# Attention and down-projection rescheduling: per-unit score issue for the stick-breaking layer, memory scores staged in SBUF, PSUM copies of down weights, moved Pool splits

A Trainium2 kernel in raw Bass, reviewed for correctness before it was run.

## The reference

~~~python
import jax, jax.numpy as jnp
from jax import lax
import numpy as np
D_MODEL = 1024
BATCH = 1
SEQ = 512
DEPTH = 2
DEC_BATCH = 1
DEC_SEQ = 64
PAST_LEN = 512
CHUNK = 64
Q_BLOCK = 128
HEAD_DIM = 64
N_HEADS = (3 * D_MODEL // 4) // HEAD_DIM
MIX_WIDTH = N_HEADS * HEAD_DIM
MEM_WIDTH = D_MODEL // 4
N_MEM_HEADS = MEM_WIDTH // HEAD_DIM
N_MEM = 256
D_FF = -(-8 * D_MODEL // (3 * 256)) * 256
N_FOX = (DEPTH + 1) // 2
N_SB = DEPTH // 2
FOX_IN = 3 * MIX_WIDTH + N_HEADS + MEM_WIDTH
SB_IN = 3 * MIX_WIDTH + MEM_WIDTH
EPS = 1e-6
SCALE = HEAD_DIM ** -0.5
kernel_name = "fox_stickbreak_memory_streaming_step"
def rmsnorm(x, g):
    xf = x.astype(jnp.float32)
    y = xf * lax.rsqrt(jnp.mean(xf * xf, axis=-1, keepdims=True) + EPS)
    return (y * g.astype(jnp.float32)).astype(x.dtype)
def to_blocks(a):
    b, t = a.shape[:2]
    return jnp.moveaxis(a.reshape((b, t // Q_BLOCK, Q_BLOCK) + a.shape[2:]), 1, 0)
def from_blocks(a):
    a = jnp.moveaxis(a, 0, 1)
    return a.reshape((a.shape[0], a.shape[1] * a.shape[2]) + a.shape[3:])
def fox_block(q, k, v, cq, ck, qpos, kpos):
    s = jnp.einsum('bqhd,bkhd->bhqk', q.astype(jnp.float32), k.astype(jnp.float32)) * SCALE
    s = s + jnp.transpose(cq, (0, 2, 1))[..., :, None] - jnp.transpose(ck, (0, 2, 1))[..., None, :]
    mask = kpos[None, :] <= qpos[:, None]
    p = jax.nn.softmax(jnp.where(mask, s, -jnp.inf), axis=-1)
    return jnp.einsum('bhqk,bkhd->bqhd', p.astype(v.dtype), v)
def sb_block(q, k, v, qpos, kpos):
    z = jnp.einsum('bqhd,bkhd->bhqk', q.astype(jnp.float32), k.astype(jnp.float32)) * SCALE
    mask = kpos[None, :] < qpos[:, None]
    u = jnp.where(mask, jax.nn.log_sigmoid(-z), 0.0)
    rest = lax.cumsum(u, axis=3, reverse=True) - u
    a = jnp.where(mask, jnp.exp(jax.nn.log_sigmoid(z) + rest), 0.0)
    return jnp.einsum('bhqk,bkhd->bqhd', a.astype(v.dtype), v)
def mem_attend(qm, mk, mv):
    s = jnp.einsum('bqhd,bmhd->bhqm', qm.astype(jnp.float32), mk.astype(jnp.float32)) * SCALE
    p = jax.nn.softmax(s, axis=-1)
    return jnp.einsum('bhqm,bmhd->bqhd', p.astype(mv.dtype), mv)
def heads(a, n):
    b, t = a.shape[:2]
    return a.reshape(b, t, n, HEAD_DIM)
def fox_mixer(hn, w_in, b_f, past):
    proj = hn @ w_in
    q, k, v, fg, qm = jnp.split(proj, [MIX_WIDTH, 2 * MIX_WIDTH, 3 * MIX_WIDTH, 3 * MIX_WIDTH + N_HEADS], axis=-1)
    q, k, v = heads(q, N_HEADS), heads(k, N_HEADS), heads(v, N_HEADS)
    logf = jax.nn.log_sigmoid((fg + b_f).astype(jnp.float32))
    t = hn.shape[1]
    if past is None:
        c = jnp.cumsum(logf, axis=1)
        pos = jnp.arange(t)
        def body(a):
            qb, cb, pb = a
            return fox_block(qb, k, v, cb, c, pb, pos)
        o = from_blocks(lax.map(body, (to_blocks(q), to_blocks(c), pos.reshape(-1, Q_BLOCK))))
    else:
        pk, pv, plf = past
        p_len = pk.shape[1]
        k_all = jnp.concatenate([pk.astype(k.dtype), k], axis=1)
        v_all = jnp.concatenate([pv.astype(v.dtype), v], axis=1)
        c_all = jnp.cumsum(jnp.concatenate([plf.astype(jnp.float32), logf], axis=1), axis=1)
        o = fox_block(q, k_all, v_all, c_all[:, p_len:], c_all, p_len + jnp.arange(t), jnp.arange(p_len + t))
    return o, heads(qm, N_MEM_HEADS), (k, v, logf)
def sb_mixer(hn, w_in, past):
    proj = hn @ w_in
    q, k, v, qm = jnp.split(proj, [MIX_WIDTH, 2 * MIX_WIDTH, 3 * MIX_WIDTH], axis=-1)
    q, k, v = heads(q, N_HEADS), heads(k, N_HEADS), heads(v, N_HEADS)
    t = hn.shape[1]
    if past is None:
        pos = jnp.arange(t)
        def body(a):
            qb, pb = a
            return sb_block(qb, k, v, pb, pos)
        o = from_blocks(lax.map(body, (to_blocks(q), pos.reshape(-1, Q_BLOCK))))
    else:
        pk, pv = past
        p_len = pk.shape[1]
        k_all = jnp.concatenate([pk.astype(k.dtype), k], axis=1)
        v_all = jnp.concatenate([pv.astype(v.dtype), v], axis=1)
        o = sb_block(q, k_all, v_all, p_len + jnp.arange(t), jnp.arange(p_len + t))
    return o, heads(qm, N_MEM_HEADS), (k, v)
def finish_layer(x, o_mix, qm, mk, mv, w_out, g_ffn, w_gate_up, w_down):
    b, t = x.shape[:2]
    o_mem = mem_attend(qm, mk, mv)
    o = jnp.concatenate([o_mix.reshape(b, t, MIX_WIDTH), o_mem.reshape(b, t, MEM_WIDTH)], axis=-1)
    x = x + o @ w_out
    gate, up = jnp.split(rmsnorm(x, g_ffn) @ w_gate_up, 2, axis=-1)
    return x + (jax.nn.silu(gate) * up) @ w_down
def setup_inputs(seed: int = 0) -> dict:
    key = jax.random.key(seed)
    ks = jax.random.split(key, 24)
    nrm = lambda k, shape, s=1.0: jax.random.normal(k, shape, jnp.float32) * s
    return {
        "x_prompt": nrm(ks[0], (BATCH, SEQ, D_MODEL)),
        "x_sample": nrm(ks[1], (DEC_BATCH, DEC_SEQ, D_MODEL)),
        "mem_prompt": nrm(ks[2], (BATCH, N_MEM, D_MODEL)),
        "cache_fox_k": nrm(ks[3], (N_FOX, DEC_BATCH, PAST_LEN, N_HEADS, HEAD_DIM)),
        "cache_fox_v": nrm(ks[4], (N_FOX, DEC_BATCH, PAST_LEN, N_HEADS, HEAD_DIM)),
        "cache_fox_logf": jax.nn.log_sigmoid(2.0 + nrm(ks[5], (N_FOX, DEC_BATCH, PAST_LEN, N_HEADS))),
        "cache_sb_k": nrm(ks[6], (N_SB, DEC_BATCH, PAST_LEN, N_HEADS, HEAD_DIM)),
        "cache_sb_v": nrm(ks[7], (N_SB, DEC_BATCH, PAST_LEN, N_HEADS, HEAD_DIM)),
        "cache_mem_k": nrm(ks[8], (DEPTH, DEC_BATCH, N_MEM, N_MEM_HEADS, HEAD_DIM)),
        "cache_mem_v": nrm(ks[9], (DEPTH, DEC_BATCH, N_MEM, N_MEM_HEADS, HEAD_DIM)),
        "g_mix": 1.0 + nrm(ks[10], (DEPTH, D_MODEL), 0.02),
        "w_in_fox": nrm(ks[11], (N_FOX, D_MODEL, FOX_IN), D_MODEL ** -0.5),
        "b_f": 2.0 + nrm(ks[12], (N_FOX, N_HEADS), 0.5),
        "w_in_sb": nrm(ks[13], (N_SB, D_MODEL, SB_IN), D_MODEL ** -0.5),
        "g_mem": 1.0 + nrm(ks[14], (DEPTH, D_MODEL), 0.02),
        "w_mem_kv": nrm(ks[15], (DEPTH, D_MODEL, 2 * MEM_WIDTH), D_MODEL ** -0.5),
        "w_out": nrm(ks[16], (DEPTH, MIX_WIDTH + MEM_WIDTH, D_MODEL), (MIX_WIDTH + MEM_WIDTH) ** -0.5),
        "g_ffn": 1.0 + nrm(ks[17], (DEPTH, D_MODEL), 0.02),
        "w_gate_up": nrm(ks[18], (DEPTH, D_MODEL, 2 * D_FF), D_MODEL ** -0.5),
        "w_down": nrm(ks[19], (DEPTH, D_FF, D_MODEL), D_FF ** -0.5),
        "g_final": 1.0 + nrm(ks[20], (D_MODEL,), 0.02),
    }
def reference(x_prompt, x_sample, mem_prompt, cache_fox_k, cache_fox_v, cache_fox_logf, cache_sb_k, cache_sb_v,
              cache_mem_k, cache_mem_v, g_mix, w_in_fox, b_f, w_in_sb, g_mem, w_mem_kv, w_out, g_ffn,
              w_gate_up, w_down, g_final):
    xp, xs = x_prompt, x_sample
    fk_p, fv_p, fl_p, sk_p, sv_p, mk_p_l, mv_p_l = [], [], [], [], [], [], []
    fk_s, fv_s, fl_s, sk_s, sv_s = [], [], [], [], []
    for i in range(DEPTH):
        j = i // 2
        mkv = rmsnorm(mem_prompt, g_mem[i]) @ w_mem_kv[i]
        mk_p, mv_p = jnp.split(mkv, 2, axis=-1)
        mk_p, mv_p = heads(mk_p, N_MEM_HEADS), heads(mv_p, N_MEM_HEADS)
        mk_p_l.append(mk_p)
        mv_p_l.append(mv_p)
        hp = rmsnorm(xp, g_mix[i])
        hs = rmsnorm(xs, g_mix[i])
        if i % 2 == 0:
            op, qmp, (k, v, lf) = fox_mixer(hp, w_in_fox[j], b_f[j], None)
            os_, qms, (k2, v2, lf2) = fox_mixer(hs, w_in_fox[j], b_f[j],
                                                (cache_fox_k[j], cache_fox_v[j], cache_fox_logf[j]))
            fk_p.append(k); fv_p.append(v); fl_p.append(lf)
            fk_s.append(k2); fv_s.append(v2); fl_s.append(lf2)
        else:
            op, qmp, (k, v) = sb_mixer(hp, w_in_sb[j], None)
            os_, qms, (k2, v2) = sb_mixer(hs, w_in_sb[j], (cache_sb_k[j], cache_sb_v[j]))
            sk_p.append(k); sv_p.append(v)
            sk_s.append(k2); sv_s.append(v2)
        xp = finish_layer(xp, op, qmp, mk_p, mv_p, w_out[i], g_ffn[i], w_gate_up[i], w_down[i])
        xs = finish_layer(xs, os_, qms, cache_mem_k[i].astype(xs.dtype), cache_mem_v[i].astype(xs.dtype),
                          w_out[i], g_ffn[i], w_gate_up[i], w_down[i])
    y_prompt = rmsnorm(xp, g_final)
    y_sample = rmsnorm(xs, g_final)
    return (y_prompt, y_sample,
            jnp.stack(fk_p), jnp.stack(fv_p), jnp.stack(fl_p), jnp.stack(sk_p), jnp.stack(sv_p),
            jnp.stack(mk_p_l), jnp.stack(mv_p_l),
            jnp.stack(fk_s), jnp.stack(fv_s), jnp.stack(fl_s), jnp.stack(sk_s), jnp.stack(sv_s))
_drawn_inputs = setup_inputs
def setup_inputs(seed=0):
    import zlib
    import numpy as np
    out = dict(_drawn_inputs(seed))
    spreads = {}
    factors = {'g_mem': 2.76, 'g_ffn': 2.871, 'g_final': 8.632, 'cache_sb_k': 8.0, 'cache_sb_v': 3.172}
    for name, (base, spread) in spreads.items():
        noise = np.random.default_rng([zlib.crc32(name.encode()), seed]).standard_normal(out[name].shape)
        drawn = base * np.exp(spread * noise) if base else spread * noise
        out[name] = __import__('jax').numpy.asarray(drawn.astype(out[name].dtype))
    for name, factor in factors.items():
        out[name] = (out[name] * factor).astype(out[name].dtype)
    return out
~~~

## The kernel before

This version passed the check below.

Parts that the change does not touch are left out, as marked.

~~~python
from contextlib import ExitStack
import concourse.bass as bass
import concourse.mybir as mybir
import numpy as np
from concourse.alu_op_type import AluOpType as ALU
F32 = mybir.dt.float32
F32R = mybir.dt.float32r
BF16 = mybir.dt.bfloat16
ACT = mybir.ActivationFunctionType
AX = mybir.AxisListType.X
P = 128
D_MODEL = 1024
SEQ = 512
DEC = 64
PAST = 512
DEPTH = 2
HD = 64
HEADS = 12
N_MEM = 256
MEM_HEADS = 4
D_FF = 2816
EPS = 1e-6
SCALE = HD ** -0.5
BIG = 1e30
TOK = DEC + SEQ
HALF = TOK // 2
KT = D_MODEL // P
FT = D_FF // P
PAIRS = HEADS // 2
MEM_PAIRS = MEM_HEADS // 2
QT = SEQ // P
MB = N_MEM // P
KEYS_S = PAST + DEC
SLAB = KT * P
IN_TILES = 2 + 3 * PAIRS
OUT_TILES = KT
GU_TILES = 2 * FT
CHUNKS = (6, 8, 8)
CHUNK0 = (0, 6, 14)
OUT_PAIRS = KT // 2
PRODUCTS = 7
CHUNK_PRODUCTS = OUT_PAIRS * PRODUCTS
LAYER_PRODUCTS = len(CHUNKS) * CHUNK_PRODUCTS
RING = 3
QCOLS = 4 * P
MKV_TILES = 4
MKV_SLABS = DEPTH * MKV_TILES
LAYER_TILES = IN_TILES + OUT_TILES + GU_TILES
LAYER_SLABS = IN_TILES + OUT_TILES + GU_TILES
ATTNS = MEM_PAIRS + PAIRS
UNITS = 2 * QT + 1
C_ID, C_MEAN, C_FOX, C_FOXS, C_SBN, C_SBNS, C_END = 0, 128, 256, 384, 448, 576, 640
SPARE = range(2, MKV_SLABS)
X_BESIDE = ((), (), (0, 1), (2,), (3,), (4,), (5,), (6, 7))
POOL_OUT = (0, 3)
# ... lines 56 to 58 left out
def build(nc, x_t, mem_t, w_mkv, w_in, w_f, w_out, w_gu, w_dn, gains, b_f, ck, cv, clf, cmk, cmv,
# ... lines 60 to 62 left out
    def sb(name, shape, dt=F32, stack=ctx):
        return stack.enter_context(nc.sbuf_tensor(name, shape, dt))
# ... lines 65 to 70 left out
    cst = sb("cst", [P, C_END])
    gain = sb("gain", [P, 7 * KT])
    mk = sb("mk", [P, DEPTH, MEM_PAIRS, N_MEM])
    mv = sb("mv", [P, DEPTH, MEM_PAIRS, MB * P])
    rstd = sb("rstd", [P, TOK])
    sumsq = sb("sumsq", [P, TOK])
    work_a = sb("work_a", [P, 2, TOK])
    work_b = sb("work_b", [P, 2, TOK])
    work_c = sb("work_c", [P, 2, TOK])
    ident_b = sb("ident_b", [P, P], BF16)
    mask_b = sb("mask_b", [P, 2, P + DEC], BF16)
    eps = sb("eps", [P, 1])
    least = sb("least", [P, 2])
    total = sb("total", [P, 2])
    inv = sb("inv", [P, 2])
    at = lambda name, shape, dt=F32: sb(name, shape, dt, region)
    qb = at("qb", [P, 2, TOK])
    q = [qb[:, i, :] for i in range(2)]
    qs = [at(f"qs{i}", [P, 2 * DEC]) for i in range(2)]
    kb = [at(f"kb{i}", [P, PAST + TOK]) for i in range(2)]
    vcs = at("vcs", [P, 2, QT, P])
    vs = at("vs", [P, 2, QT, P])
    vc, v = ([t[:, i] for i in range(2)] for t in (vcs, vs))
    vn = [at(f"vn{i}", [P, P]) for i in range(2)]
    vf_z = at("vf_z", [P, DEC + TOK])
# ... lines 96 to 131 left out
    psum = lambda name, shape: ctx.enter_context(nc.psum_tensor(name, shape, F32))
# ... lines 133 to 136 left out
    sem = lambda name: ctx.enter_context(nc.semaphore(name))
# ... lines 138 to 204 left out
    cum_dram = nc.dram_tensor("cum_dram", (HEADS, PAST + TOK), F32).ap()
# ... lines 206 to 211 left out
    def layer_slab(layer):
        return MKV_SLABS + layer * LAYER_SLABS
    def gu_slab(layer):
        return layer_slab(layer) + IN_TILES + OUT_TILES
    def layer_tile(layer):
        return MKV_SLABS + layer * LAYER_TILES
    LAYER_USE = [2, 8 + ATTNS * UNITS, 12 + 2 * ATTNS * UNITS]
    def attn_use(layer, a):
        return LAYER_USE[layer] + (4 if layer == 0 else 2) + a * UNITS
    MEM_ROUNDS = 2 * QT + 1
    PAIR_ROUNDS = 1 + 2 * QT + 2
    LAYER_ROUNDS = MEM_PAIRS * MEM_ROUNDS + PAIRS * PAIR_ROUNDS
    class Call:
        def __init__(self, layer, half, par, mem=False, tiles=(), spread=(0,) * UNITS, fill=0):
            self.layer, self.par, self.mem = layer, par, mem
            self.a = a = half * 2 + par
# ... lines 228 to 249 left out
        def sample_out(self):
            return score[:, 0, 0:P] if self.last else out_ps[:, 0:P]
        def buf(self, u):
            return (self.par + u) % 2
        def used(self, u):
            return self.use + (u + 1)
        def parts(self, u):
            w = self.width(u)
            if w > 512:
                return [(score[:, self.buf(u), 0:PAST], slice(0, PAST)), (out_ps[:, 0:DEC], slice(PAST, w))]
            return [(score[:, self.buf(u), 0:w], slice(0, w))]
        def width(self, u):
            if u == 2 * QT:
                return N_MEM if self.mem else KEYS_S
            return N_MEM if self.mem else (u // 2 + 1) * P
        def turned_round(self, u):
            return self.round + (u if self.mem else u + 1)
    def calls(eng, layer, call):
        def pair(half, par, t, fill=0):
            return Call(layer, half, par, False, [(t + c, "qkv"[c]) for c in range(3)],
                        (1, 3, 3, 3, 2, 3, 2, 3, 4), fill)
        mem0 = Call(layer, 0, 0, True, [(2, "k")], (1,) * 8 + (0,))
        mem1 = Call(layer, 0, 1, True, [(3, "q"), (4, "v")], (2,) * 7 + (1, 1))
        pair0 = pair(1, 0, 5)
        last = Call(layer, ATTNS // 2 - 1, 1, False, [(IN_TILES, "o"), (IN_TILES + 1, "o")],
                    (0, 1, 2, 1, 1, 0, 0, 1, 1) + (1,) * 7)
        call(mem0, None, mem1)
        call(mem1, mem0, pair0)
        call(pair0, mem1, pair(1, 1, 8))
        for i in range((PAIRS - 2) // 2):
            odd, even = pair(i + 1, 1, 8, i), pair(i + 2, 0, 11, i)
            call(odd, pair(i + 1, 0, 5, i), even)
            call(even, odd, pair(i + 2, 1, 14, i))
        call(last, pair(ATTNS // 2 - 1, 0, 5), None)
    def f_tile(j):
        chunk = max(c for c in range(len(CHUNKS)) if CHUNK0[c] <= j)
        i, odd = divmod(j - CHUNK0[chunk], 2)
        return CHUNK0[chunk] + odd * (CHUNKS[chunk] // 2) + i
    def tail(layer, chunk):
        return (layer * len(CHUNKS) + chunk) * 5
    TAIL = ((5, 4), (3, 2), (6, 5), (4, 3), (7, 6))
    def d_pair(layer, chunk, m):
        return (layer * len(CHUNKS) + chunk) * OUT_PAIRS + m
    def d_weight(pair, r):
        return (d_raw[:, 0, :], d_sum[:, 0, :], d_sum[:, 1, :], d_raw[:, 3 - pair % 2, :],
                d_sum[:, 0, :], d_sum[:, 1, :], d_raw[:, 2 + pair % 2, :])[r]
    F_OF = (0, 1, 4, 2, 5, 3, 6)
    ADD_TO = ((0, 0), (1, 1), (0, 1), (0, 0), (1, 1), (0, 1), (1, 0))
    def d_bank(pair, r):
        if r % 2 == 0:
            return score[:, pair % 2, 0:HALF]
        return turned[:, 0:HALF] if r == 3 else out_ps[:, 0:HALF]
    block = ctx.enter_context(nc.Block())
    @block.sync
    def _(sp):
        def slab(s, par, src, cols=SLAB):
            if isinstance(s, int) and s in SPARE:
                sp.dma_start(raw(s, par), src).then_inc(spare_in[s - 2], 16)
                return
            at_least(sp, wlo_made, s - 7 if isinstance(s, int) and s < 10 else s - 1)
            sp.dma_start(w_raw[:, par, 0:cols], src).then_inc(w_arrived[par], 16)
        def cache(layer, half, par, mem):
            c = Call(layer, half, par, mem)
            at_least(sp, out_ready, 0 if layer == 0 and mem else c.out - (2 if mem else 3))
            if mem:
                sp.dma_start(kb[par][:, 0:N_MEM], cmk[layer, par]).then_inc(cache_in[par], 16)
                sp.dma_start(vc[par][:, 0:MB, :], cmv[layer, par].rearrange("p (j c) -> p j c", j=MB)) \
                    .then_inc(cache_in[par], 16)
# ... lines 318 to 320 left out
            if layer == 0:
                sp.wait_ge(cum_out, 16)
                for hd in range(2):
# ... lines 324 to 326 left out
                    sp.dma_start(ckbs[par][hd * HD:(hd + 1) * HD, :],
                                 row[:, 0:KEYS_S].to_broadcast([HD, KEYS_S])).then_inc(cum_in[par], 16)
            sp.wait_ge(out_ready, c.out - 2)
            sp.dma_start(vc[par][:, :, :], cv[layer, bass.ds(c.pair, 1)].rearrange("a p (j c) -> (a p) j c", j=QT)) \
# ... lines 331 to 423 left out
    def _(pool):
# ... lines 425 to 456 left out
        for layer in range(DEPTH):
# ... lines 458 to 476 left out
            def sums(chunk, m):
# ... lines 478 to 480 left out
                def first():
                    if pair:
                        pool.wait_ge(dlo_made, (pair - 1) * PRODUCTS + 5)
                    pool.wait_ge(d_in[0], 16 * (pair + 1))
                    pool.wait_ge(d_in[1 + pair % 2], 16 * (pair + 1))
                    pool.tensor_tensor(one, a21, a22, ALU.add).then_inc(sums_made, 1)
                def second():
                    if pair:
                        pool.wait_ge(dlo_made, (pair - 1) * PRODUCTS + 6)
                    pool.wait_ge(sums_made, pair * 4 + 1)
                    pool.tensor_tensor(two, one, a11, ALU.subtract).then_inc(sums_made, 1)
                def third():
                    pool.wait_ge(dlo_made, pair * PRODUCTS + 2)
                    pool.wait_ge(sums_made, pair * 4 + 2)
                    pool.tensor_tensor(one, a11, a21, ALU.subtract).then_inc(sums_made, 1)
                def fourth():
                    pool.wait_ge(dlo_made, pair * PRODUCTS + 3)
                    pool.wait_ge(d_in[2 - pair % 2], 16 * (pair + 1))
                    pool.tensor_tensor(two, a12, two, ALU.subtract).then_inc(sums_made, 1)
                return first, second, third, fourth
            for chunk, count in enumerate(CHUNKS):
                ahead = 2 * (CHUNK0[chunk] + count)
                nxt = [t for t in range(ahead, ahead + 2) if t < GU_TILES or layer < DEPTH - 1]
                first, second, third, fourth = sums(chunk, 0)
                for t in range(2 * CHUNK0[chunk] + 2, ahead):
                    if t == ahead - 1:
                        first()
                        second()
                    low(gu_slab(layer) + t, t % 2)
                third()
                fourth()
                for m in range(1, OUT_PAIRS):
                    for made in sums(chunk, m):
                        made()
                    for t in nxt[m - 1:m]:
                        low(gu_slab(layer) + t, t % 2)
                    if chunk == len(CHUNKS) - 1:
                        for n in range(2 * m - 2, 2 * m):
                            add_square(2 * layer + 2, n)
            for n in range(KT - 2, KT):
                if n < KT - 1 or layer < DEPTH - 1:
                    add_square(2 * layer + 2, n)
        for k in POOL_OUT:
            pool.wait_ge(rstd_made, 2 * DEPTH + 2)
            pool.wait_ge(x_gained, POOL_OUT.index(k) + 1)
            pool.tensor_tensor(x[:, k, :], x[:, k, :], rstd[:, :], ALU.mult).then_inc(y_made_pool, 1)
    @block.tensor
    def _(pe):
        def passes(par, k, hi, lo, tpar, first, last):
            width = hi.shape[-1]
            cuts = ((0, HALF), (HALF, TOK)) if width == TOK else ((0, width),)
            parts = ((w_hi, hi), (w_hi, lo), (w_lo, hi))
# ... lines 533 to 537 left out
        def begin(s, t):
            pe.wait_ge(wlo_made, s + 1)
            at_least(pe, acc_free, t - 1)
        def product(s, t, par, tpar, hi, lo, kts=KT, k0=0, first=True, last=True, before=None):
            begin(s, t)
            for k in range(kts):
# ... lines 544 to 547 left out
            mm.then_inc(slab_done, 1)
        def norm_sum(norm, use):
            pe.wait_ge(sq_added, (KT - 1) * (norm + 1))
            pe.wait_ge(score_free, use)
            for h in range(2):
                pe.matmul(score[:, h, 0:HALF], mean, sumsq[:, h * HALF:(h + 1) * HALF],
                          start=True, stop=True).then_inc(score_ready, 1)
        def turn_mem(s):
            n = 2 * (s // MKV_TILES) + s % 2
# ... lines 557 to 561 left out
        for s in range(MKV_SLABS):
# ... lines 563 to 565 left out
            if s == 1:
                pe.wait_ge(const_in, 16)
                pe.wait_ge(m_sum_made, 1)
                for h in range(2):
                    pe.matmul(score[:, h, 0:P], mean, m_sum[:, h * P:(h + 1) * P],
                              start=True, stop=True).then_inc(score_ready, 1)
            if s and (s - 1) % MKV_TILES >= 2:
                turn_mem(s - 1)
        def mask_on(c, u, out):
            mask = mask_b[:, int(c.stick), P:] if u == 2 * QT else mask_b[:, int(c.stick), 0:P]
            width = mask.shape[-1]
            return pe.matmul(out[:, out.shape[-1] - width:], ident_b[:, :], mask, start=False, stop=True)
        def scores(c, i):
            if i == 0:
                pe.wait_ge(qkv_ready, c.qk)
            pe.wait_ge(score_free, c.use + 2 * i)
            keys, own = (mk[:, c.layer, c.par, :], 0) if c.mem else (kb[c.par], KEYS_S)
            cols = slice(DEC + i * P, DEC + (i + 1) * P)
            outs = [score[:, c.buf(2 * i + hd), 0:c.width(2 * i)] for hd in range(2)]
            for hd in range(2):
                rows = slice(hd * HD, (hd + 1) * HD)
                mm = pe.matmul(outs[hd], q[c.par][rows, cols], keys[rows, own:own + c.width(2 * i)],
                               start=True, stop=c.mem)
                if c.mem:
                    mm.then_inc(score_ready, 1)
            if not c.mem:
                for hd in range(2):
                    mask_on(c, 2 * i + hd, outs[hd]).then_inc(score_ready, 1)
        def scores_sample(c):
            pe.wait_ge(cache_in[c.par], c.caches)
            if not c.mem:
                pe.wait_ge(out_free, c.out)
            pe.wait_ge(score_free, c.use + (2 * QT - 1))
            parts = c.parts(2 * QT)
            for n, (out, cols) in enumerate(parts):
                mm = pe.matmul(out, qs[c.par][:, :], kb[c.par][:, cols],
                               start=True, stop=c.mem or n < len(parts) - 1)
            if not c.mem:
                mm = mask_on(c, 2 * QT, parts[-1][0])
            mm.then_inc(score_ready, 1)
        def turn_blocks(n, tile, blocks, beside=None):
            pe.wait_ge(turned_free, n)
# ... lines 608 to 620 left out
        def values(c):
            pe.wait_ge(turned_free, c.turned_round(2 * QT - 1) + 1)
            if not c.mem:
                pe.wait_ge(score_free, c.used(2 * QT))
            at_least(pe, out_free, c.out)
            count = MB if c.mem else QT
# ... lines 627 to 646 left out
        def attention(c, prev, nxt):
            done = [0]
            def fill(pieces):
                for g in range(done[0], done[0] + pieces):
                    n, k = divmod(g, c.per)
# ... lines 652 to 666 left out
            for u in range(UNITS):
# ... lines 668 to 670 left out
                if u == 0 and prev is not None:
                    turn(prev, 2 * QT)
                    values(prev)
                    turn_rest(prev)
                if u == 1 and not c.mem:
                    pe.wait_ge(qkv_ready, c.qkv)
                    turn_blocks(c.round, vf[:, DEC:], QT)
                if u == 3 and prev is not None:
                    values_sample(prev)
                fill(half)
                if u:
                    turn(c, u - 1)
                if u in (0, 2, 4):
                    scores(c, u // 2 + 1)
                elif u == 6:
                    scores_sample(c)
                elif u == 7 and nxt is not None:
                    scores(nxt, 0)
            if nxt is None:
                fill(2)
                turn(c, 2 * QT)
                fill(1)
                values(c)
                turn_rest(c)
                fill(1)
                values_sample(c)
                fill(1)
                pe.wait_ge(out_free, c.out + 2)
                for n in range(2):
                    passes(n, PAIRS - 1, o_hi[:, PAIRS - 1, :], o_lo[:, PAIRS - 1, :], n, False, True) \
                        .then_inc(slab_done, 1)
                    if n == 0:
                        fill(2)
        for layer in range(DEPTH):
# ... lines 705 to 710 left out
            if layer == 0:
                pe.wait_ge(wf_lo_made, 1)
                pe.wait_ge(score_free, LAYER_USE[layer] + 2)
                for h in range(2):
                    for k in range(KT):
                        parts = ((wf_hi, xg_hi), (wf_hi, xg_lo), (wf_lo, xg_hi))
                        for n, (w, a) in enumerate(parts):
                            mm = pe.matmul(score[0:HEADS, h, 0:HALF], w[:, k * HEADS:(k + 1) * HEADS],
                                           a[:, k, h * HALF:(h + 1) * HALF],
                                           start=(k == 0 and n == 0), stop=(k == KT - 1 and n == 2))
                    mm.then_inc(score_ready, 1)
            product(s0 + 1, t0 + 1, 1, 1, xg_hi, xg_lo)
            pe.wait_ge(zeroed, 5 * (layer + 1))
# ... lines 724 to 735 left out
            def down(chunk, m):
                pair, kts = d_pair(layer, chunk, m), CHUNKS[chunk] // 2
                for r in range(PRODUCTS):
                    n = pair * PRODUCTS + r
                    bank, f = d_bank(pair, r), F_OF[r]
                    pe.wait_ge(dlo_made, n + 1)
                    if r == 0:
                        at_least(pe, x_added, (pair - 1) * PRODUCTS)
# ... lines 744 to 751 left out
                    for k in range(kts):
                        if m == 0 and r == 0:
                            pe.wait_ge(flo_made, layer * FT + CHUNK0[chunk] + 2 * k + 1)
                        if m == 0 and r > 1 and k == kts - 1:
                            pe.wait_ge(tail_lo, tail(layer, chunk) + r - 1)
                        hi, lo = (w[:, n % RING, k * P:(k + 1) * P] for w in (d_hi, d_lo))
                        for q, (w, a) in enumerate(((hi, f_hi), (hi, f_lo), (lo, f_hi))):
# ... lines 759 to 780 left out
    def _(act):
# ... lines 782 to 827 left out
        for s in range(MKV_SLABS):
# ... lines 829 to 839 left out
            if s == 6:
                act.wait_ge(wf_in, 32)
                act.activation(wf_hi[:, :], wf_raw[:, :], ACT.Copy).then_inc(wf_hi_made, 1)
            for m in X_BESIDE[s]:
                split_x(0, m, 0)
# ... lines 845 to 849 left out
        def softplus(c, u):
            b, w = c.buf(u), c.width(u)
            act.wait_ge(score_ready, c.used(u))
            for z, cols in c.parts(u):
                act.activation(work_c[:, b, cols], z, ACT.Abs)
            act.drain()
            flat = work_c[:, b, 0:w]
            act.activation(flat, flat, ACT.Exp, scale=-1.0)
            act.drain()
            act.activation(flat, flat, ACT.Ln, bias=1.0).then_inc(soft_ready, 1)
        def exponential(c, u):
            b, w = c.buf(u), c.width(u)
            act.wait_ge(exp_in, c.unit + (u + 1))
            if c.stick:
                act.activation(work_b[:, b, 0:w], work_a[:, b, 0:w], ACT.Exp).then_inc(probs_ready, 1)
            else:
                src = score[:, b, 0:w] if c.mem else work_a[:, b, 0:w]
                act.activation(work_b[:, b, 0:w], src, ACT.Exp, bias=least[:, b:b + 1],
                               scale=-1.0, accum_out=total[:, b:b + 1]).then_inc(exp_out, 1)
                if c.mem:
                    act.drain()
                    act.sem_inc(score_free, 1)
        def copy_round(n, out, src):
            act.wait_ge(turned_ready, n + 1)
            act.activation(out, src, ACT.Copy).then_inc(turned_free, 1)
        def copy_turned(c, u):
            n = c.width(u) // P
            if u < 2 * QT:
                i, hd = divmod(u, 2)
                if u == 0 and not c.mem:
                    act.wait_ge(turned_ready, c.turned_round(u) + 1)
                    act.activation(vn[c.par][:, :], turned[:, P:2 * P], ACT.Copy)
                copy_round(c.turned_round(u), pt[hd][:, 0:n, i * P:(i + 1) * P],
                           turned[:, 0:n * P].rearrange("p (j q) -> p j q", j=n))
# ... lines 884 to 887 left out
        def out_high(c, n):
            act.wait_ge(out_ready, c.out + (n + 1))
            tile = bass.ds(c.o_tile, 1)
            if n == 0:
                act.activation(o_hi[:, tile, DEC:], out_ps[:, :].rearrange("p (a c) -> p a c", a=1),
                               ACT.Copy).then_inc(out_hi, 1)
                return
            for hd in range(2):
                rows = slice(hd * HD, (hd + 1) * HD)
                src = c.sample_out()[rows, hd * DEC:(hd + 1) * DEC]
                last = act.activation(o_hi[rows, tile, 0:DEC], src.rearrange("p (a c) -> p a c", a=1), ACT.Copy)
            last.then_inc(out_hi, 1)
        def attention(c, prev, nxt):
            if prev is None and c.stick:
                softplus(c, 0)
            for u in range(UNITS):
                if c.stick and u + 1 < UNITS:
                    softplus(c, u + 1)
                if c.mem:
                    exponential(c, u)
                if u + 1 == UNITS and nxt is not None and nxt.stick:
                    softplus(nxt, 0)
                if not c.mem:
                    exponential(c, u)
                if u == 0 and prev is not None:
                    copy_turned(prev, 2 * QT)
                if u == 1 and prev is not None:
                    out_high(prev, 0)
                if u == 1 and not c.mem:
                    copy_round(c.round, v[c.par][:, :, :], turned[:, :].rearrange("p (j c) -> p j c", j=QT))
                if u:
                    copy_turned(c, u - 1)
                if u == 4 and prev is not None:
                    out_high(prev, 1)
                if u in c.starts:
                    n = c.starts.index(u)
                    if c.tiles[n][0] != IN_TILES + 1:
                        high(c.slabs[n] + 1, (c.tiles[n][0] + 1) % 2)
                if u == 1 and not c.mem:
                    act.wait_ge(qkv_ready, c.qkv)
                    pair = bass.ds(c.pair, 1)
                    act.dma_start(k_o[c.layer, pair].rearrange("a p c -> (a p) c"), kb[c.par][:, PAST:]) \
# ... lines 930 to 936 left out
        for layer in range(DEPTH):
# ... lines 938 to 940 left out
            if layer == 0:
# ... lines 942 to 946 left out
                act.drain()
                act.activation(soft, soft, ACT.Ln, bias=1.0).then_inc(gate_soft, 1)
                act.wait_ge(cum_made, 1)
                act.dma_start(cum_dram, cum[:, :]).then_inc(cum_out, 16)
# ... lines 951 to 960 left out
            def gate_up(j):
# ... lines 962 to 967 left out
                act.wait_ge(gated, n)
                act.activation(work_b[:, 0, :], work_a[:, 0, :], ACT.Silu).then_inc(silu_made, 1)
                chunk = max(c for c in range(len(CHUNKS)) if CHUNK0[c] <= j)
                i, odd = divmod(j - CHUNK0[chunk], 2)
# ... lines 972 to 978 left out
                src = f_new[:, 3:8, :] if odd else f_new[:, 0:2, :]
                act.activation(f_hi[:, own, i, :], src, ACT.Copy).then_inc(fhi_made, 1)
            def tail_high(chunk, b):
                src, own = TAIL[b]
                act.wait_ge(tail_new, tail(layer, chunk) + b + 1)
                act.activation(f_hi[:, own, CHUNKS[chunk] // 2 - 1, :], f_new[:, src, :], ACT.Copy)                     .then_inc(tail_hi, 1)
            def d_high(chunk, p):
                m, r = divmod(p, PRODUCTS)
                pair, cols = d_pair(layer, chunk, m), CHUNKS[chunk] * HD
                n = pair * PRODUCTS + r
                at_least(act, d_done, n - RING + 1)
                if r == 0:
                    act.wait_ge(d_in[0], 16 * (pair + 1))
                elif r == 3:
                    act.wait_ge(d_in[2 - pair % 2], 16 * (pair + 1))
                elif r == 6:
                    act.wait_ge(d_in[1 + pair % 2], 16 * (pair + 1))
                else:
                    act.wait_ge(sums_made, pair * 4 + (1, 2, 0, 3, 4)[r - 1])
                act.activation(d_hi[:, n % RING, 0:cols], d_weight(pair, r)[:, 0:cols], ACT.Copy) \
                    .then_inc(dhi_made, 1)
            def split_new(m):
                split_x(2 * layer + 2, m, 1 if layer == 0 else None)
                if layer == DEPTH - 1 and m in POOL_OUT:
                    act.drain()
                    act.activation(x[:, m, :], x[:, m, :], ACT.Copy,
                                   scale=gain[:, 6 * KT + m:6 * KT + m + 1]).then_inc(x_gained, 1)
            act.wait_ge(kv_stored, 32 * PAIRS * (layer + 1))
            for chunk, count in enumerate(CHUNKS):
                for j in range(CHUNK0[chunk], CHUNK0[chunk] + count):
                    if j == CHUNK0[chunk] + count - 1:
                        for p in range(RING):
# ... lines 1011 to 1033 left out
    def _(dve):
        def x_low(norm, m, g):
            dve.wait_ge(xhi_made, KT * norm + m + 1)
            dve.scalar_tensor_tensor(out=xg_lo[:, m, :], in0=x[:, m, :],
                                     scalar=gain[:, g * KT + m:g * KT + m + 1],
                                     in1=xg_hi[:, m, :].bitcast(F32), op0=ALU.mult,
                                     op1=ALU.subtract).then_inc(xlo_made, 1)
        def mem_low(layer, ks):
            for k in ks:
                dve.wait_ge(m_hi_made, layer * KT + k + 1)
                c = (2 + layer) * KT + k
                dve.scalar_tensor_tensor(out=m_lo[layer][:, k, :], in0=m_raw[:, k, :], scalar=gain[:, c:c + 1],
                                         in1=m_hi[layer][:, k, :].bitcast(F32), op0=ALU.mult,
                                         op1=ALU.subtract).then_inc(m_lo_made, 1)
        dve.memset(eps[:, :], EPS).then_inc(eps_set, 1)
        def low(s):
            dve.wait_ge(whi_made, s + 1)
            dve.tensor_tensor(w_lo[s % 2][:, :], raw(s, s % 2), w_hi[s % 2][:, :].bitcast(F32),
                              ALU.subtract).then_inc(wlo_made, 1)
        low(0)
        dve.wait_ge(gain_in, 16)
        mem_low(0, range(KT))
        low(1)
        dve.wait_ge(m_sq_made, 2)
        dve.tensor_reduce(m_sum, m_sq.rearrange("p k c -> p c k"), AX, ALU.add).then_inc(m_sum_made, 1)
        low(2)
        dve.wait_ge(rstd_made, 1)
# ... lines 1061 to 1087 left out
            dve.wait_ge(slab_done, slab + 1)
            for hd in range(2):
                rows, cols = slice(hd * HD, (hd + 1) * HD), slice(hd * DEC, (hd + 1) * DEC)
                dve.scalar_tensor_tensor(out=qs[par][rows, cols], in0=acc[rows, tpar, 0, 0:DEC], scalar=scale,
                                         in1=rstd[rows, 0:DEC], op0=ALU.mult, op1=ALU.mult)
            return tile_out(slab, tpar, [(q[par], slice(0, P), scale)])
        def front(c, u):
            b, w, sample = c.buf(u), c.width(u), u == 2 * QT
            i, hd = divmod(u, 2)
            wide = work_a[:, b, 0:w]
            if c.stick:
                dve.wait_ge(probs_ready, c.unit + (u - 1))
                dve.wait_ge(soft_ready, c.pair * UNITS + (u + 1))
                tail = work_c[:, b, 0:w]
                for z, cols in c.parts(u):
                    dve.scalar_tensor_tensor(out=work_a[:, b, cols], in0=z, scalar=0.0, in1=work_c[:, b, cols],
                                             op0=ALU.max, op1=ALU.add)
                dve.drain()
                dve.tensor_tensor_scan(tail[:, ::-1], wide[:, ::-1], wide[:, ::-1], 0.0,
                                       ALU.add, ALU.bypass)
                dve.drain()
                for z, cols in c.parts(u):
                    last = dve.tensor_tensor(work_a[:, b, cols], z, work_c[:, b, cols], ALU.subtract)
                last.then_inc(exp_in, 1)
                dve.drain()
                dve.sem_inc(score_free, 1)
                return
            dve.wait_ge(score_ready, c.used(u))
            lowest = least[:, b:b + 1]
            if c.mem:
                dve.tensor_reduce(lowest, score[:, b, 0:w], AX, ALU.min).then_inc(exp_in, 1)
                return
            if u == 0:
                dve.wait_ge(cum_in[c.par], c.cums)
            gate_k = ckbs[c.par] if sample else ckb[c.par][:, hd, :]
            for n, (z, cols) in enumerate(c.parts(u)):
                if n:
                    dve.drain()
                last = dve.tensor_tensor_reduce(work_a[:, b, cols], z, gate_k[:, cols], 1.0, lowest if n else 3e38,
                                                ALU.add, ALU.min, lowest)
            last.then_inc(exp_in, 1)
            dve.drain()
            dve.sem_inc(score_free, 1)
        def normalize(c, u):
            b, w = c.buf(u), c.width(u)
            dve.wait_ge(exp_out, c.unit + (u + 1))
            dve.reciprocal(inv[:, b:b + 1], total[:, b:b + 1])
# ... lines 1135 to 1137 left out
        def out_low(c, n):
            dve.wait_ge(out_hi, c.out + (n + 1))
            tile = bass.ds(c.o_tile, 1)
            if n == 0:
                dve.tensor_tensor(o_lo[:, tile, DEC:], out_ps[:, :].rearrange("p (a c) -> p a c", a=1),
                                  o_hi[:, tile, DEC:].bitcast(F32), ALU.subtract).then_inc(out_free, 1)
                return
            for hd in range(2):
# ... lines 1146 to 1150 left out
        def fill_out(c, n):
# ... lines 1152 to 1157 left out
            else:
# ... lines 1159 to 1162 left out
                last = tile_out(slab, t % 2, [(vf[:, :], slice(0, P), None)])
            last.then_inc(qkv_ready, 1)
            dve.drain()
            dve.sem_inc(acc_free, 1)
        def attention(c, prev, nxt):
            if prev is None:
                front(c, 0)
# ... lines 1170 to 1186 left out
        for layer in range(DEPTH):
# ... lines 1188 to 1192 left out
            if layer == 0:
# ... lines 1194 to 1208 left out
                last.then_inc(cum_made, 1)
            queries(s0 + 1, 1, 1, -SCALE).then_inc(qkv_ready, 1)
            dve.drain()
            dve.sem_inc(acc_free, 1)
# ... lines 1213 to 1226 left out
            def gate_up(j):
# ... lines 1228 to 1230 left out
                if i == 0 and not odd and chunk + layer:
                    dve.wait_ge(d_done, d_pair(layer, chunk, 0) * PRODUCTS)
                tile_out(j * 2 + sg, 0, [(work_a[:, 0, :], slice(0, P), None)]).then_inc(gated, 1)
                dve.drain()
                dve.sem_inc(acc_free, 1)
# ... lines 1236 to 1240 left out
                if j == CHUNK0[chunk] + CHUNKS[chunk] - 1:
                    dve.tensor_tensor(f_new[:, 4, :], acc[:, 1, 1, 0:HALF], work_b[:, 0, HALF:], ALU.mult)
                    dve.drain()
                    dve.tensor_tensor(f_new[:, 5, :], f_new[:, 4, :], f_new[:, 1, :], ALU.subtract)                         .then_inc(tail_new, 1)
                    dve.tensor_tensor(f_new[:, 3, :], acc[:, 1, 0, 0:HALF], work_b[:, 0, 0:HALF], ALU.mult)                         .then_inc(tail_new, 1)
                    dve.drain()
                    dve.sem_inc(acc_free, 1)
# ... lines 1248 to 1261 left out
                dve.wait_ge(fhi_made, j + n - chunk - layer * len(CHUNKS))
                dve.tensor_tensor(f_lo[:, own, i, :], src, f_hi[:, own, i, :].bitcast(F32), ALU.subtract)                     .then_inc(flo_made, 1)
            def tail_block(chunk, b):
                out, one, two = (6, 4, 2) if b == 2 else (7, 3, 5)
                dve.tensor_tensor(f_new[:, out, :], f_new[:, one, :], f_new[:, two, :], ALU.subtract)                     .then_inc(tail_new, 2 if b == 2 else 1)
            def tail_low(chunk, b):
                src, own = TAIL[b]
                at = CHUNKS[chunk] // 2 - 1
                dve.wait_ge(tail_hi, tail(layer, chunk) + b + 1)
                dve.tensor_tensor(f_lo[:, own, at, :], f_new[:, src, :], f_hi[:, own, at, :].bitcast(F32),
                                  ALU.subtract).then_inc(tail_lo, 1)
            def d_low(chunk, p):
                m, r = divmod(p, PRODUCTS)
                pair, cols = d_pair(layer, chunk, m), CHUNKS[chunk] * HD
                n = pair * PRODUCTS + r
                dve.wait_ge(dhi_made, n + 1)
                dve.tensor_tensor(d_lo[:, n % RING, 0:cols], d_weight(pair, r)[:, 0:cols],
                                  d_hi[:, n % RING, 0:cols].bitcast(F32), ALU.subtract).then_inc(dlo_made, 1)
            def d_add(chunk, p):
                m, r = divmod(p, PRODUCTS)
                pair = d_pair(layer, chunk, m)
                a, h = ADD_TO[r]
                out = x[:, 2 * m + a, h * HALF:(h + 1) * HALF]
                dve.wait_ge(d_done, pair * PRODUCTS + r + 1)
                dve.tensor_tensor(out, d_bank(pair, r), out, ALU.add).then_inc(x_added, 1)
            dve.wait_ge(kv_stored, 32 * PAIRS * (layer + 1))
            for chunk, count in enumerate(CHUNKS):
                for j in range(CHUNK0[chunk], CHUNK0[chunk] + count):
                    if j == CHUNK0[chunk] + count - 1:
# ... lines 1291 to 1337 left out
def kernel(x_prompt, x_sample, mem_prompt, cache_fox_k, cache_fox_v, cache_fox_logf, cache_sb_k,
# ... lines 1339 to 1342 left out
    A = np.asarray
    W = HEADS * HD
# ... lines 1345 to 1387 left out
    args = {n: nc.dram_tensor("in_" + n, a.shape, F32, kind="ExternalInput").ap() for n, a in arrays.items()}
    args |= {n: nc.dram_tensor("out_" + n, s, F32, kind="ExternalOutput").ap() for n, s in outs.items()}
# ... lines 1390 to 1406 left out
~~~

## The change

The change cuts contention on the SBUF port that VectorE shares with GpSimd, and frees PSUM score banks sooner. Memory-attention scores go through `tensor_tensor_reduce` with a `zero` tile into `work_a`, so VectorE alone releases the score bank. The stick-breaking scan takes its unused second input from PSUM, and ScalarE leaves a PSUM copy of most down-projection weights so that `d_low` has one SBUF input. In the stick-breaking layer TensorE issues scores one unit at a time through `scores_one`, with the projection spread moved to match; two Pool splits beside the down-projection are moved too.

~~~diff
--- before.py
+++ after.py
@@ -79,8 +79,9 @@
     work_c = sb("work_c", [P, 2, TOK])
     ident_b = sb("ident_b", [P, P], BF16)
     mask_b = sb("mask_b", [P, 2, P + DEC], BF16)
     eps = sb("eps", [P, 1])
+    zero = sb("zero", [P, N_MEM])
     least = sb("least", [P, 2])
     total = sb("total", [P, 2])
     inv = sb("inv", [P, 2])
     at = lambda name, shape, dt=F32: sb(name, shape, dt, region)
@@ -266,9 +267,9 @@
             return self.round + (u if self.mem else u + 1)
     def calls(eng, layer, call):
         def pair(half, par, t, fill=0):
             return Call(layer, half, par, False, [(t + c, "qkv"[c]) for c in range(3)],
-                        (1, 3, 3, 3, 2, 3, 2, 3, 4), fill)
+                        (2, 2, 2, 3, 3, 3, 3, 3, 3) if layer else (1, 3, 3, 3, 2, 3, 2, 3, 4), fill)
         mem0 = Call(layer, 0, 0, True, [(2, "k")], (1,) * 8 + (0,))
         mem1 = Call(layer, 0, 1, True, [(3, "q"), (4, "v")], (2,) * 7 + (1, 1))
         pair0 = pair(1, 0, 5)
         last = Call(layer, ATTNS // 2 - 1, 1, False, [(IN_TILES, "o"), (IN_TILES + 1, "o")],
@@ -293,8 +294,11 @@
     def d_weight(pair, r):
         return (d_raw[:, 0, :], d_sum[:, 0, :], d_sum[:, 1, :], d_raw[:, 3 - pair % 2, :],
                 d_sum[:, 0, :], d_sum[:, 1, :], d_raw[:, 2 + pair % 2, :])[r]
     F_OF = (0, 1, 4, 2, 5, 3, 6)
+    def d_copy(pair, p):
+        n = pair * PRODUCTS + p % PRODUCTS
+        return acc[:, n // 2 % 2, n % 2, :] if p >= RING and p % PRODUCTS not in (1, 4) else None
     ADD_TO = ((0, 0), (1, 1), (0, 1), (0, 0), (1, 1), (0, 1), (1, 0))
     def d_bank(pair, r):
         if r % 2 == 0:
             return score[:, pair % 2, 0:HALF]
@@ -507,17 +511,20 @@
                         first()
                         second()
                     low(gu_slab(layer) + t, t % 2)
                 third()
+                for t in nxt[0:1]:
+                    low(gu_slab(layer) + t, t % 2)
                 fourth()
                 for m in range(1, OUT_PAIRS):
                     for made in sums(chunk, m):
                         made()
-                    for t in nxt[m - 1:m]:
-                        low(gu_slab(layer) + t, t % 2)
                     if chunk == len(CHUNKS) - 1:
                         for n in range(2 * m - 2, 2 * m):
                             add_square(2 * layer + 2, n)
+                for t in nxt[1:2]:
+                    pool.wait_ge(dlo_made, (d_pair(layer, chunk, 0) + OUT_PAIRS) * PRODUCTS)
+                    low(gu_slab(layer) + t, t % 2)
             for n in range(KT - 2, KT):
                 if n < KT - 1 or layer < DEPTH - 1:
                     add_square(2 * layer + 2, n)
         for k in POOL_OUT:
@@ -590,8 +597,17 @@
                     mm.then_inc(score_ready, 1)
             if not c.mem:
                 for hd in range(2):
                     mask_on(c, 2 * i + hd, outs[hd]).then_inc(score_ready, 1)
+        def scores_one(c, u):
+            i, hd = divmod(u, 2)
+            if u == 0:
+                pe.wait_ge(qkv_ready, c.qk)
+            pe.wait_ge(score_free, c.use + u - 1)
+            rows, out = slice(hd * HD, (hd + 1) * HD), score[:, c.buf(u), 0:c.width(u)]
+            pe.matmul(out, q[c.par][rows, DEC + i * P:DEC + (i + 1) * P], kb[c.par][rows, KEYS_S:KEYS_S + c.width(u)],
+                      start=True, stop=False)
+            mask_on(c, u, out).then_inc(score_ready, 1)
         def scores_sample(c):
             pe.wait_ge(cache_in[c.par], c.caches)
             if not c.mem:
                 pe.wait_ge(out_free, c.out)
@@ -679,14 +695,18 @@
                     values_sample(prev)
                 fill(half)
                 if u:
                     turn(c, u - 1)
-                if u in (0, 2, 4):
+                if c.stick and u < 7:
+                    scores_one(c, u + 1)
+                elif not c.stick and u in (0, 2, 4):
                     scores(c, u // 2 + 1)
-                elif u == 6:
+                elif u == (7 if c.stick else 6):
                     scores_sample(c)
-                elif u == 7 and nxt is not None:
+                elif u == 7 and nxt is not None and not nxt.stick:
                     scores(nxt, 0)
+                elif u == 8 and nxt is not None and nxt.stick:
+                    scores_one(nxt, 0)
             if nxt is None:
                 fill(2)
                 turn(c, 2 * QT)
                 fill(1)
@@ -862,14 +882,10 @@
             act.wait_ge(exp_in, c.unit + (u + 1))
             if c.stick:
                 act.activation(work_b[:, b, 0:w], work_a[:, b, 0:w], ACT.Exp).then_inc(probs_ready, 1)
             else:
-                src = score[:, b, 0:w] if c.mem else work_a[:, b, 0:w]
-                act.activation(work_b[:, b, 0:w], src, ACT.Exp, bias=least[:, b:b + 1],
+                act.activation(work_b[:, b, 0:w], work_a[:, b, 0:w], ACT.Exp, bias=least[:, b:b + 1],
                                scale=-1.0, accum_out=total[:, b:b + 1]).then_inc(exp_out, 1)
-                if c.mem:
-                    act.drain()
-                    act.sem_inc(score_free, 1)
         def copy_round(n, out, src):
             act.wait_ge(turned_ready, n + 1)
             act.activation(out, src, ACT.Copy).then_inc(turned_free, 1)
         def copy_turned(c, u):
@@ -902,14 +918,11 @@
                 softplus(c, 0)
             for u in range(UNITS):
                 if c.stick and u + 1 < UNITS:
                     softplus(c, u + 1)
-                if c.mem:
-                    exponential(c, u)
                 if u + 1 == UNITS and nxt is not None and nxt.stick:
                     softplus(nxt, 0)
-                if not c.mem:
-                    exponential(c, u)
+                exponential(c, u)
                 if u == 0 and prev is not None:
                     copy_turned(prev, 2 * QT)
                 if u == 1 and prev is not None:
                     out_high(prev, 0)
@@ -994,8 +1007,11 @@
                 elif r == 6:
                     act.wait_ge(d_in[1 + pair % 2], 16 * (pair + 1))
                 else:
                     act.wait_ge(sums_made, pair * 4 + (1, 2, 0, 3, 4)[r - 1])
+                copy = d_copy(pair, p)
+                if copy is not None:
+                    act.activation(copy[:, 0:cols], d_weight(pair, r)[:, 0:cols], ACT.Copy)
                 act.activation(d_hi[:, n % RING, 0:cols], d_weight(pair, r)[:, 0:cols], ACT.Copy) \
                     .then_inc(dhi_made, 1)
             def split_new(m):
                 split_x(2 * layer + 2, m, 1 if layer == 0 else None)
@@ -1044,8 +1060,9 @@
                 c = (2 + layer) * KT + k
                 dve.scalar_tensor_tensor(out=m_lo[layer][:, k, :], in0=m_raw[:, k, :], scalar=gain[:, c:c + 1],
                                          in1=m_hi[layer][:, k, :].bitcast(F32), op0=ALU.mult,
                                          op1=ALU.subtract).then_inc(m_lo_made, 1)
+        dve.memset(zero[:, :], 0.0)
         dve.memset(eps[:, :], EPS).then_inc(eps_set, 1)
         def low(s):
             dve.wait_ge(whi_made, s + 1)
             dve.tensor_tensor(w_lo[s % 2][:, :], raw(s, s % 2), w_hi[s % 2][:, :].bitcast(F32),
@@ -1096,15 +1113,16 @@
             i, hd = divmod(u, 2)
             wide = work_a[:, b, 0:w]
             if c.stick:
                 dve.wait_ge(probs_ready, c.unit + (u - 1))
+                whole = score[:, b, 0:w] if w <= 512 else wide
                 dve.wait_ge(soft_ready, c.pair * UNITS + (u + 1))
                 tail = work_c[:, b, 0:w]
                 for z, cols in c.parts(u):
                     dve.scalar_tensor_tensor(out=work_a[:, b, cols], in0=z, scalar=0.0, in1=work_c[:, b, cols],
                                              op0=ALU.max, op1=ALU.add)
                 dve.drain()
-                dve.tensor_tensor_scan(tail[:, ::-1], wide[:, ::-1], wide[:, ::-1], 0.0,
+                dve.tensor_tensor_scan(tail[:, ::-1], wide[:, ::-1], whole[:, ::-1], 0.0,
                                        ALU.add, ALU.bypass)
                 dve.drain()
                 for z, cols in c.parts(u):
                     last = dve.tensor_tensor(work_a[:, b, cols], z, work_c[:, b, cols], ALU.subtract)
@@ -1113,14 +1131,11 @@
                 dve.sem_inc(score_free, 1)
                 return
             dve.wait_ge(score_ready, c.used(u))
             lowest = least[:, b:b + 1]
-            if c.mem:
-                dve.tensor_reduce(lowest, score[:, b, 0:w], AX, ALU.min).then_inc(exp_in, 1)
-                return
-            if u == 0:
+            if u == 0 and not c.mem:
                 dve.wait_ge(cum_in[c.par], c.cums)
-            gate_k = ckbs[c.par] if sample else ckb[c.par][:, hd, :]
+            gate_k = zero if c.mem else ckbs[c.par] if sample else ckb[c.par][:, hd, :]
             for n, (z, cols) in enumerate(c.parts(u)):
                 if n:
                     dve.drain()
                 last = dve.tensor_tensor_reduce(work_a[:, b, cols], z, gate_k[:, cols], 1.0, lowest if n else 3e38,
@@ -1273,10 +1288,12 @@
             def d_low(chunk, p):
                 m, r = divmod(p, PRODUCTS)
                 pair, cols = d_pair(layer, chunk, m), CHUNKS[chunk] * HD
                 n = pair * PRODUCTS + r
+                copy = d_copy(pair, p)
+                whole = d_weight(pair, r) if copy is None else copy
                 dve.wait_ge(dhi_made, n + 1)
-                dve.tensor_tensor(d_lo[:, n % RING, 0:cols], d_weight(pair, r)[:, 0:cols],
+                dve.tensor_tensor(d_lo[:, n % RING, 0:cols], whole[:, 0:cols],
                                   d_hi[:, n % RING, 0:cols].bitcast(F32), ALU.subtract).then_inc(dlo_made, 1)
             def d_add(chunk, p):
                 m, r = divmod(p, PRODUCTS)
                 pair = d_pair(layer, chunk, m)
~~~

## The check

The check is the build for the chip, then a run in the instruction-level simulator with its race detector on. The run must end, and the outputs must be finite and agree with the reference within bounds. The ways it can end:

A. it passes
B. a data race: two accesses to the same memory (SBUF, PSUM or DRAM) that nothing orders, a PSUM bank conflict among them
C. a semaphore race: a wait that different increments can meet, or an increment or clear that is not ordered with a wait and can change what the wait sees
D. deadlock or hang: instructions wait on each other for ever, whether the build finds the cycle, the simulator stops, or the run times out
E. NaN or inf turns up in an output or on the way
F. wrong values: finite, but they differ from the reference by more than the check allows
G. a read of memory that was never written or still holds another tile's data, or an access out of bounds
H. the build refuses the kernel: no space, an operand or instruction that the hardware rules do not allow, or a check of the builder such as low-precision accumulation
I. the chip stops the program with an error

## The review, before the run

**Score issue in the stick layer (highest risk).** Bank reuse is right. `scores_one` waits `score_free >= c.use + u - 1`, so the unit two back, which had the same bank, is released. For u = 0 that is unit 7 of the previous call, also the same bank. Every unit is issued once: 1 to 7 at u = 0..6, the sample at u = 7, and the next call's unit 0 at u = 8.

Among what moved is the moment unit 1 appears. Previously `scores(nxt, 0)` made units 0 and 1 together at u = 7 of the previous call. Now unit 1 is made in the call's own iteration 0, at the end of this TensorE order:
- `turn(prev, 2 * QT)`
- `values(prev)`
- `turn_rest(prev)`
- `fill(half)`
- `scores_one(c, 1)`

ScalarE's order in the same iteration is unchanged:
- `softplus(c, 1)`
- `exponential(c, 0)`
- `copy_turned(prev, 2 * QT)`

Take layer 1 with c the second pair and prev the first, and let R be prev's `round`. `PAIR_ROUNDS = 1 + 2 * QT + 2` gives a pair's sample two rounds, R+9 and R+10. Its 576 keys are four full blocks, which fill the 512-column `turned` bank, plus 64 keys left over.

`turn` uses round R+9. `values` needs `turned_free >= R+9`, which unit 7's copy already gave. `turn_rest` uses round R+10. Its body is not shown, but by the `turn_blocks` rule `pe.wait_ge(turned_free, n)` it needs `turned_free >= R+10`. That increment is ScalarE's copy of round R+9, inside `copy_turned(prev, 2 * QT)`.

ScalarE has not reached that copy. It sits in `softplus(c, 1)` at `act.wait_ge(score_ready, c.used(u))`, which needs `use + 2`. Only `use + 1` has been posted, because the missing increment belongs to `scores_one(c, 1)`, behind `turn_rest` on TensorE. Each engine waits for the other.

The first pair escapes: its predecessor is a memory call, with one sample round (`MEM_ROUNDS = 2 * QT + 1`). Layer 0 keeps paired issue and has no softplus.

**Memory calls through `work_a`.** `front` now posts `score_free` once per unit and ScalarE's increment is gone, so counts match. `work_a[b]` is rewritten at unit u+2, after `normalize(u)` has waited on `exp_out`, the order `least` already relied on. An alias of `work_a` in the hidden declarations, such as `cum` during its DMA, would race; none is shown.

**Scan.** Only in1 changes and `ALU.bypass` ignores it. There is one PSUM input, `w <= 512` keeps it in one bank, and the read precedes the `score_free` increment. Safe.

**PSUM weight copies.** Four `acc` banks rotate with n. Copy n+4 waits `d_done >= n + 2`, and product n cannot run before `dlo_made >= n + 1`, so VectorE's read is finished. The last product of a chunk also waits for its `dlo_made`, so later projections into `acc` are ordered if TensorE keeps chunk order.

The delicate copy is p = 3, into `acc[:, 1, 1]`, which the tail's `f_new[:, 4, :]` reads. Product 0 does not depend on that read, so safety needs `tail_high(chunk, 0)` to come before it on ScalarE, in hidden lines. p = 6 is covered by product 3's `tail_lo` wait.

**Pool splits.** `low(nxt[0])` now precedes `fourth()`, so ScalarE's `high` of that slab must come before `d_high` p = 5. `low(nxt[1])` now waits for every `dlo_made` of the chunk, so SP must not queue the slab that needs it ahead of the last weight pair. Both orders are hidden.

**Spread.** (2,2,2,3,3,3,3,3,3) sums to 24, and tiles still start at u = 0, 3, 6.

**Space and writes.** `zero` costs 1 KiB per partition and is written at the start of VectorE's program.

Least trusted: `scores_one(c, u + 1)` at u = 0 behind `turn_rest(prev)`, against `softplus(c, u + 1)` ahead of `copy_turned(prev, 2 * QT)`.

A 10%, B 9%, C 2%, D 73%, E 1%, F 2%, G 1%, H 2%, I 0%

Forecast: D.

## The result

The version deadlocked.

~~~text
DeadlockException: Deadlock detected!
simulate(): machine quiescent with 42 timeline(s) still parked — deadlock:
  core 0 I-1072: parked on SemWait { wait: SyncWait { sync_type: semaphore, id: 115, ant_name: Some("whi_made"), wait_mode: sem_ge_reg, wait_value: None, wait_reg: Some("Pool_tmp_1069") }, receive_overhead_ns: 35 }
  core 0 I-1073: parked on DeviceAcquire { device: Engine { engine: Pool, component: WAIT_STAGE }, role: OTHER, parts: DeviceParts { mask: 65535, mode: 0 } }
  core 0 I-10865: parked on SemWait { wait: SyncWait { sync_type: semaphore, id: 119, ant_name: Some("score_ready"), wait_mode: sem_ge_imm, wait_value: Some(103), wait_reg: None }, receive_overhead_ns: 8 }
  core 0 I-10866: parked on DeviceAcquire { device: Engine { engine: Activation, component: WAIT_STAGE }, role: OTHER, parts: DeviceParts { mask: 65535, mode: 0 } }
  core 0 I-13994: parked on SemWait { wait: SyncWait { sync_type: semaphore, id: 124, ant_name: Some("soft_ready"), wait_mode: sem_ge_imm, wait_value: Some(3), wait_reg: None }, receive_overhead_ns: 7 }
  core 0 I-13995: parked on DeviceAcquire { device: Engine { engine: DVE, component: WAIT_STAGE }, role: OTHER, parts: DeviceParts { mask: 65535, mode: 0 } }
  core 0 I-405: parked on SemWait { wait: SyncWait { sync_type: semaphore, id: 127, ant_name: Some("out_ready"), wait_mode: sem_ge_imm, wait_value: Some(20), wait_reg: None }, receive_overhead_ns: 0 }
  core 0 I-6045: parked on DeviceAcquire { device: Engine { engine: PE, component: WAIT_STAGE }, role: OTHER, parts: DeviceParts { mask: 65535, mode: 0 } }
  core 0 I-6045: parked on SemWait { wait: SyncWait { sync_type: semaphore, id: 126, ant_name: Some("turned_free"), wait_mode: sem_ge_imm, wait_value: Some(107), wait_reg: None }, receive_overhead_ns: 29 }
  core 0 I-6046: parked on DeviceAcquire { device: Engine { engine: PE, component: WAIT_STAGE }, role: OTHER, parts: DeviceParts { mask: 65535, mode: 0 } }
  core 0 I-6048: parked on DeviceAcquire { device: Engine { engine: PE, component: WAIT_STAGE }, role: OTHER, parts: DeviceParts { mask: 65535, mode: 0 } }
  core 0 I-6049: parked on DeviceAcquire { device: Engine { engine: PE, component: WAIT_STAGE }, role: OTHER, parts: DeviceParts { mask: 65535, mode: 0 } }
  core 0 I-6050: parked on DeviceAcquire { device: Engine { engine: PE, component: WAIT_STAGE }, role: OTHER, parts: DeviceParts { mask: 65535, mode: 0 } }
  core 0 I-6051: parked on DeviceAcquire { device: Engine { engine: PE, component: WAIT_STAGE }, role: OTHER, parts: DeviceParts { mask: 65535, mode: 0 } }
[cut]
~~~

## The repair

A later version passed the same check. Against the failing version:

~~~diff
--- before.py
+++ after.py
@@ -690,28 +690,28 @@
                     turn_rest(prev)
                 if u == 1 and not c.mem:
                     pe.wait_ge(qkv_ready, c.qkv)
                     turn_blocks(c.round, vf[:, DEC:], QT)
                 if u == 3 and prev is not None:
                     values_sample(prev)
                 fill(half)
                 if u:
                     turn(c, u - 1)
-                if c.stick and u < 7:
-                    scores_one(c, u + 1)
+                if u == 6:
+                    scores_sample(c)
+                elif u > 6 and nxt is not None and nxt.stick:
+                    scores_one(nxt, u - 7)
+                elif u == 7 and nxt is not None:
+                    scores(nxt, 0)
+                elif c.stick and u < 6:
+                    scores_one(c, u + 2)
                 elif not c.stick and u in (0, 2, 4):
                     scores(c, u // 2 + 1)
-                elif u == (7 if c.stick else 6):
-                    scores_sample(c)
-                elif u == 7 and nxt is not None and not nxt.stick:
-                    scores(nxt, 0)
-                elif u == 8 and nxt is not None and nxt.stick:
-                    scores_one(nxt, 0)
             if nxt is None:
                 fill(2)
                 turn(c, 2 * QT)
                 fill(1)
                 values(c)
                 turn_rest(c)
                 fill(1)
                 values_sample(c)
                 fill(1)
~~~

## Why

**Which call and unit.** VectorE waits for `soft_ready` 3. `front` asks for `c.pair * UNITS + (u + 1)`, so this is unit 2 of the first stick-breaking pair.

ScalarE's `score_ready` 103 agrees. `LAYER_USE[1]` is 8 + 8·9 = 80, and `attn_use(1, 2)` is 80 + 2 + 18 = 100, so `used(2)` is 103. ScalarE is in iteration 1 of that pair, at `softplus(c, u + 1)`.

**Code order in iteration u = 1.** TensorE:
1. `turn_blocks(c.round, vf[:, DEC:], QT)`, the V round.
2. `turn(c, u - 1)`, which is unit 0, round `c.round + 1`.
3. `scores_one(c, u + 1)`, which is unit 2.

ScalarE:
1. `softplus(c, u + 1)`, which is unit 2.
2. `exponential(c, u)`.
3. `copy_round(c.round, v[c.par][:, :, :], ...)`, which frees the V round.

TensorE stands at step 2. It waits for the V round to be copied, and ScalarE's step 3 does that. ScalarE stands at step 1. It waits for the scores of unit 2, and TensorE's step 3 makes them. Neither can go on.

**The 107.** `turn_mem` numbers four rounds, 0 to 3. Layer 0 has `LAYER_ROUNDS` = 2·9 + 6·11 = 84, and layer 1's two memory calls have 18. That puts the first pair's round at 106, if `Call.round` counts from 4 (its line is left out). `turn(c, 0)` then waits for `turned_free` 107, as printed. Without the offset 107 would be unit 4's turn in iteration 5, when unit 2's scores would long have been issued, so that reading does not fit.

**Why it was safe before.** `scores(c, u // 2 + 1)` at u = 0 issued units 2 and 3 together, an iteration ahead of `softplus(c, 2)`. The change issues only unit u + 1 in iteration u, and issues it after the turn, while ScalarE wants that unit at the start of the same iteration.

By the printed order, the turns of the later iterations do not close this cycle. `turn(c, u - 1)` needs the copy of unit u - 2, which ScalarE made in iteration u - 1. Iteration 1 does not, because the copy it needs is the V copy, made in that same iteration after the softplus.

**The other waits shown** are consequences. VectorE needs ScalarE's softplus. SP's `out_ready` and Pool's `whi_made` wait for work that TensorE and ScalarE have not reached; their exact trips are not counted here.

**The repair.** `elif c.stick and u < 6:` with `scores_one(c, u + 2)` issues unit 2 in iteration 0, ahead of the V turn. That removes this cycle.

`elif u > 6 and nxt is not None and nxt.stick:` with `scores_one(nxt, u - 7)` issues units 0 and 1 in the previous call's iterations 7 and 8. It goes with the lead of two, and it also takes unit 1 out from behind `turn_rest(prev)`. `if u == 6:` moves the sample of a stick call from 7 back to 6.

The bank still has its release: `scores_one(c, u + 2)` waits `score_free` at `c.use + u + 1`, the count that includes unit u, which had the same bank. This is a cure, since it changes the order of work and not the checker's view.

For layer 0 the reordered branches issue as before. The `zero` tile, the scan's PSUM input, `d_copy`, the moved Pool splits and the new spread all stay in the passing version, so they are not enough to cause the deadlock, and the cycle above does not rest on them.

**Not settled.** Whether the second pair's iteration 0 would also have locked at `turn_rest(prev)` is not run: the simulator stopped earlier, and that body is left out.

## On a chip

Yes: each engine's program order and the semaphore values are fixed by the code, so TensorE and ScalarE would wait for each other on a chip too and the execute would run into its timeout. This rests on the code and on the Trainium skill's "Debugging Trainium Hangs", which names an unsatisfiable set of semaphore waits as a cause of hangs; no run on a chip is shown.

## The review in hindsight

The letter and the mechanism were right. The deciding step was to set TensorE's order against ScalarE's: `scores_one(c, u + 1)` behind a turn, `softplus(c, u + 1)` ahead of the copy that the turn waits for.

The place was wrong. The review put the lock in iteration 0 of the second pair, where ScalarE would have waited for `score_ready` 109 + 2 = 111. The run stopped at 103, in iteration 1 of the first pair.

The faulty step is "The first pair escapes: its predecessor is a memory call, with one sample round". It tested only iteration 0 and took the rest of the call as safe.

The printed code shows the nearer cycle. On TensorE `if u == 1 and not c.mem:` issues the V round just before `turn(c, u - 1)`. On ScalarE the matching `copy_round(c.round, ...)` stands under the same `u == 1`, after the softplus. `turned_round` adds one for the V round, so unit 0's turn waits for that copy. The body of `turn` is left out too, but its wait can be inferred from `turned_round` and the first line of `turn_blocks`, while the review's own site leaned also on the unseen `turn_rest`. That site may be a second lock; it was not reached.

## What to carry to other kernels

When a change shortens how far ahead one engine issues work, write out both engines' order for each iteration and check that no item is issued behind a wait whose release stands after that item's consumer. Do this for every special iteration, such as one with an extra transpose round, because the steady state can pass with a lead that a single extra round breaks. When one call seems to escape, carry the check through its remaining iterations before moving on.
